# A change to a kernel

A Trainium2 kernel in Tile. Each change is traced through the code before it is run; then its result is given, and at the end why.

## The inputs

From the reference program:

~~~python
D_MODEL = 2048
BATCH = 1
SEQ = 512
DEPTH = 2
D_MIX = D_MODEL
CONV_W = D_MIX // 4
CONV_K = 3
SB_HEADS = 8
SB_HD = 128
SB_W = SB_HEADS * SB_HD
SB_BLOCK = 128
GLA_HEADS = 4
GLA_W = D_MIX - CONV_W - SB_W
GLA_DV = GLA_W // GLA_HEADS
GLA_DK = GLA_DV // 2
GLA_LR = 16
GLA_TAU = 16.0
GLA_CHUNK = 64
EPS = 1e-6
IN_SPLITS = (CONV_W,) * 4 + (SB_W,) * 4 + (GLA_HEADS * GLA_DK,) * 2 + (GLA_W,) * 2 + (GLA_LR,)
N_IN = sum(IN_SPLITS)
kernel_name = "hybrid_conv_stickbreak_gla_parallel"
_drawn_inputs = setup_inputs
def setup_inputs(seed: int = 0) -> dict:
    key = jax.random.key(seed)
    ks = jax.random.split(key, 12)
    f32 = jnp.float32
    n = lambda k, shape: jax.random.normal(k, shape, f32)
    x = n(ks[0], (BATCH, SEQ, D_MODEL))
    norm_g = 1.0 + 0.02 * n(ks[1], (DEPTH, D_MODEL))
    w_in = n(ks[2], (DEPTH, D_MODEL, N_IN)) * D_MODEL ** -0.5
    conv_w = n(ks[3], (DEPTH, CONV_K, CONV_W)) * CONV_K ** -0.5
    conv_b = 0.02 * n(ks[4], (DEPTH, CONV_W))
    sb_qn_g = 1.0 + 0.02 * n(ks[5], (DEPTH, SB_HD))
    sb_kn_g = 1.0 + 0.02 * n(ks[6], (DEPTH, SB_HD))
    gla_w_up = n(ks[7], (DEPTH, GLA_LR, GLA_HEADS * GLA_DK)) * GLA_LR ** -0.5
    gla_b_up = 0.02 * n(ks[8], (DEPTH, GLA_HEADS * GLA_DK))
    gla_on_g = 1.0 + 0.02 * n(ks[9], (DEPTH, GLA_DV))
    w_out = n(ks[10], (DEPTH, D_MIX, D_MODEL)) * (D_MIX ** -0.5) * 0.5
    return {"x": x, "norm_g": norm_g, "w_in": w_in, "conv_w": conv_w, "conv_b": conv_b,
            "sb_qn_g": sb_qn_g, "sb_kn_g": sb_kn_g, "gla_w_up": gla_w_up, "gla_b_up": gla_b_up,
            "gla_on_g": gla_on_g, "w_out": w_out}
def setup_inputs(seed=0):
    import zlib
    import numpy as np
    out = dict(_drawn_inputs(seed))
    spreads = {}
    factors = {'norm_g': 4.135,
     'conv_b': 26.472,
     'sb_qn_g': 35.278,
     'sb_kn_g': 35.661,
     'gla_b_up': 63.602,
     'gla_on_g': 64.0}
    for name, (base, spread) in spreads.items():
        noise = np.random.default_rng([zlib.crc32(name.encode()), seed]).standard_normal(out[name].shape)
        drawn = base * np.exp(spread * noise) if base else spread * noise
        out[name] = __import__('jax').numpy.asarray(drawn.astype(out[name].dtype))
    for name, factor in factors.items():
        out[name] = (out[name] * factor).astype(out[name].dtype)
    return out
~~~

## The kernel

This version passes the check below. Parts that the changes do not touch are left out, as marked.

~~~python
import concourse.bass as bass
import concourse.tile as tile
from concourse import bass_isa, mybir
from concourse._compat import with_exitstack
F32 = mybir.dt.float32
F16 = mybir.dt.float16
BF16 = mybir.dt.bfloat16
I32 = mybir.dt.int32
U8 = mybir.dt.uint8
AF = mybir.ActivationFunctionType
ALU = mybir.AluOpType
AX = mybir.AxisListType
LNEXP = "natural_log_exp_and_others"
PSUM = bass.MemoryType.PSUM
DRAM = bass.MemoryType.DRAM
P = 128
EPS = 1e-6
TAU = 16.0
XBITS = 7.0
RED = bass_isa.ReduceOp
MAGIC = 12582912.0
CV_H, CV_B, CV_C, CV_G = 0, 512, 1024, 1536
SB_Q, SB_K, SB_V, SB_G = 2048, 3072, 4096, 5120
GL_Q, GL_K, GL_V, GL_G, GL_LR = 6144, 6400, 6656, 7168, 7680
CHUNKS = ((((3, 0), (2, 512)), (3, 2)), (((0, 0), (1, 128)), (0, 1)))
SEVEN = {"gla": (), "conv0": (1,), "sb": (1,2), "conv1": (0,), "out": (2, 3, 4, 5, 6)}
@with_exitstack
def hybrid_trunk(ctx, tc, x, norm_g, w_in, conv_w, conv_b, sb_qn_g, sb_kn_g,
                 gla_w_up, gla_b_up, gla_on_g, w_out, out):
    nc = tc.nc
    V, S, G, T = nc.vector, nc.scalar, nc.gpsimd, nc.tensor
    depth, D = norm_g.shape
    seq = x.shape[1]
    KT = D // P
    NT = seq // P
    HK = KT // 2
    GW = 256
    LR = 16
    GX = GW + LR
    QK4 = HK // 2
    WT = QK4 * GX
    NG = D // GW
    const = ctx.enter_context(tc.tile_pool(name="const", bufs=1))
    stage = ctx.enter_context(tc.tile_pool(name="stage", bufs=4))
    wpool = ctx.enter_context(tc.tile_pool(name="wpool", bufs=6))
    big = ctx.enter_context(tc.tile_pool(name="big", bufs=2))
    work = ctx.enter_context(tc.tile_pool(name="work", bufs=2))
    small = ctx.enter_context(tc.tile_pool(name="small", bufs=2))
    psp = ctx.enter_context(tc.tile_pool(name="psp", bufs=3, space=PSUM))
    psz = ctx.enter_context(tc.tile_pool(name="psz", bufs=2, space=PSUM))
    psm = ctx.enter_context(tc.tile_pool(name="psm", bufs=1, space=PSUM))
    dram = ctx.enter_context(tc.tile_pool(name="dram", bufs=1, space=DRAM))
    uid = [0]
    def nm(s):
        uid[0] += 1
        return f"{s}_{uid[0]}"
    def sm(n, tag, bufs=None):
        return small.tile([P, n], F32, tag=tag, name=nm(tag), bufs=bufs)
    def wk(shape, tag, bufs=None, dt=F32):
        return work.tile(shape, dt, tag=tag, name=nm(tag), bufs=bufs)
    def newbig(tag, shape, dt):
        return big.tile(shape, dt, tag="big", name=nm(tag))
    def bank(pool, tag):
        return pool.tile([P, 512], F32, tag=tag, name=nm("ps" + tag))
    def bank2():
        return psz.tile([P, 2, 512], F32, tag="z", name=nm("psz"))
    S.preload_act_table_set(LNEXP)
    xin = x.rearrange("b s d -> (b s) d")
    xs = dram.tile([seq, D], F32, tag="xs", name="xs")
    mixd = dram.tile([KT, P, seq], F32, tag="mixd", name="mixd")
    xt = [newbig("x", [P, 2, D], F32) for _ in range(2)]
    def xload(t):
        nc.sync.dma_start(xt[t // 2][:, t % 2, :], xin[t * P:(t + 1) * P, :])
    grow = wk([4, D // 4], "e")
    nc.sync.dma_start(grow, norm_g[0].rearrange("(r c) -> r c", r=4))
    ngr = const.tile([P, depth, KT], F32, tag="ngr", name="ngr")
    S.dma_start(ngr, norm_g.rearrange("l (p k) -> p l k", k=KT))
    xload(0)
    order = tc.manual_schedule(engines={mybir.EngineType.DVE, mybir.EngineType.Activation})
    order.__enter__()
    ones = const.tile([P, 1], F32, tag="ones", name="ones")
    V.memset(ones, 1.0)
    epst = const.tile([P, 1], F32, tag="epst", name="epst")
    V.memset(epst, EPS)
    colno = wk([P, P], "th", 2)
    V.tensor_tensor_scan(colno, ones.to_broadcast([P, P]), ones.to_broadcast([P, P]), -1.0, ALU.mult, ALU.add)
    parno = wk([P, 32], "raw")
    V.transpose(parno, colno[:, :32])
    for q in range(1, 4):
        qs = slice(32 * q, 32 * q + 32)
        V.tensor_scalar(parno[qs], parno[qs], 32.0 * q, None, ALU.add)
    pno = parno[:, :1]
    ident = const.tile([P, P], F32, tag="ident", name="ident")
    V.tensor_scalar(ident, colno, pno, None, ALU.is_equal)
    LEV = [64, 32, 16, 8, 4, 2, 1, 0]
    masks = const.tile([P, len(LEV), P], U8, tag="masks", name="masks")
    def make_masks():
        bits = wk([P, 2, P], "e", dt=I32)
        V.tensor_copy(bits[:, 0, :], colno)
        V.tensor_copy(bits[:, 1, :], pno.to_broadcast([P, P]))
        V.tensor_tensor(bits[:, 0, :], bits[:, 0, :], bits[:, 1, :], ALU.bitwise_xor)
        far = bits[:, 1, :].bitcast(F32)
        V.tensor_copy(far, bits[:, 0, :])
        V.tensor_scalar(bits[:, 1, :], bits[:, 1, :], 0x7F800000, None, ALU.bitwise_and)
        for li, h in enumerate(LEV):
            V.tensor_scalar(masks[:, li, :], far, float(h), None, ALU.is_equal)
    avg = const.tile([P, 1], F32, tag="avg", name="avg")
    G.memset(avg, 1.0 / P)
    HT = P // 2
    def gains(l):
        gb = [wk([P, D // 2], "g") for _ in range(2)]
        for h in range(2):
            S.dma_start(gb[h], norm_g[l, h * (D // 2):(h + 1) * (D // 2)].partition_broadcast(P))
        return gb
    NP = depth * (12 + 4 + 1 + 1 + 2 + 1)
    prow = wk([NP, P], "e")
    base = {}
    rows = []
    r = 0
    for nm_, ap, n in (
        ("cw", conv_w.rearrange("l j (k c) -> (l j k) c", c=P), depth * 12),
        ("cb", conv_b.rearrange("l (k c) -> (l k) c", c=P), depth * 4),
        ("qn", sb_qn_g, depth),
        ("kn", sb_kn_g, depth),
        ("bu", gla_b_up.rearrange("l (k c) -> (l k) c", c=P), depth * 2),
# ... lines 126 to 130 left out
    par = const.tile([P, NP], F32, tag="par", name="par")
    def pcol(k, i):
        return par[:, base[k] + i:base[k] + i + 1]
    def allmax(src, n, tag):
        gm = sm(n, tag + "gm")
        G.partition_all_reduce(gm, src, P, RED.absmax)
        return gm
    def pow2(dst, m, lift, tag):
        c = sm(dst.shape[-1], tag + "pc")
        V.tensor_scalar(c, m, 2.0 ** -90, None, ALU.max)
        V.tensor_scalar(c.bitcast(I32), c.bitcast(I32), 0x7F800000, None, ALU.bitwise_and)
        V.tensor_scalar(dst, c, 2.0 ** lift, None, ALU.mult)
    def rsqrt(dst, src, scale, n, tag):
        r0 = sm(n, tag + "r0")
        S.activation(r0, src, AF.Ln, scale=scale, bias=epst)
        S.activation(r0, r0, AF.Exp, scale=-0.5)
        m = sm(n, tag + "rm")
        V.tensor_scalar(m, src, scale, EPS, ALU.mult, ALU.add)
        t = sm(n, tag + "rt")
        V.scalar_tensor_tensor(t, r0, -0.5, r0, ALU.mult, ALU.mult)
        V.tensor_tensor(t, t, m, ALU.mult)
        V.scalar_tensor_tensor(dst, t, 1.5, r0, ALU.add, ALU.mult)
    identb = const.tile([P, P], BF16, tag="identb", name="identb")
    V.tensor_copy(identb, ident)
    gb = []
    g3 = wk([4, 3, D // 4], "qp", 1, BF16)
    def gain_bits(i):
        S.activation(g3[:, i, :], grow, AF.Copy)
        if i < 2:
            V.tensor_tensor(grow, grow, g3[:, i, :], ALU.subtract)
    gps_ = [bank2(), bank2()]
    def spread(h):
        for a in range(2):
            r = 2 * h + a
            for i in range(3):
                T.matmul(gps_[h][:, a, :], identb[:4, r:r + 1].to_broadcast([4, P]), g3[:, i, :], start=i == 0,
                         stop=i == 2)
    def gain_copy(h):
        gb.append(wk([P, D // 2], "g"))
        S.activation(gb[h], gps_[h].rearrange("p a c -> p (a c)"), AF.Copy)
    xun = const.tile([P, depth], F32, tag="xun", name="xun")
    kg = const.tile([P, depth, P], F32, tag="kg", name="kg")
    zun = const.tile([P, depth], F32, tag="zun", name="zun")
    nzun = const.tile([P, depth], F32, tag="nzun", name="nzun")
    nbu = const.tile([P, depth, 2], F32, tag="nbu", name="nbu")
    onmax = const.tile([P, depth], F32, tag="onmax", name="onmax")
    gmx = sm(depth, "gmx")
    gain_bits(0)
    V.tensor_reduce(gmx, ngr, AX.X, ALU.max, apply_absolute_value=True)
    gps = bank(psm, "m")
    T.transpose(gps[:depth, :P], gmx, ident)
    gtop = sm(depth + 1, "gtop")
    gain_bits(1)
# ... lines 184 to 186 left out
    V.tensor_reduce(gtop[:depth, depth:], gps[:depth, :P], AX.X, ALU.max)
    V.tensor_scalar(gtop[:depth, :depth], ident[:depth, :depth], gtop[:depth, depth:], None, ALU.mult)
    T.matmul(gps[:, P:P + depth], ones[:depth].to_broadcast([depth, P]), gtop[:depth, :depth], start=True, stop=True)
    pow2(xun, gps[:, P:P + depth], -XBITS, "x")
    xsc = const.tile([P, depth], F32, tag="xsc", name="xsc")
    xub = const.tile([P, depth], F32, tag="xub", name="xub")
    V.tensor_scalar(xub, xun.bitcast(I32), 1.0, (50 - 127 - MAGIC) * 2.0 ** 23, ALU.mult, ALU.add)
    V.tensor_scalar(xsc.bitcast(I32), xun.bitcast(I32), -1.0, float(254 << 23), ALU.mult, ALU.add)
    negi = wk([P, P], "ga", dt=F16)
    V.tensor_scalar(negi, ident, -1.0, None, ALU.mult)
    cmask = const.tile([P, P], BF16, tag="cmask", name="cmask")
    V.tensor_scalar(cmask, colno, pno, -1e30, ALU.is_ge, ALU.mult)
    def layer_consts():
        pps = bank(psm, "m")
        T.transpose(pps[:, :NP], prow, ident[:NP, :NP])
        V.tensor_copy(par, pps[:, :NP])
        for l in range(depth):
            V.tensor_reduce(onmax[:, l:l + 1], pcol("on", l), AX.X, ALU.max, apply_absolute_value=True)
            V.tensor_scalar(onmax[:, l:l + 1], onmax[:, l:l + 1], float(P) ** 0.5, None, ALU.mult)
            gq = sm(2, "kg")
            V.scalar_tensor_tensor(gq[:, 0:1], pcol("qn", l), float(P) ** -0.5, pcol("kn", l), ALU.mult, ALU.mult)
            V.tensor_scalar(gq[:, 1:2], allmax(gq[:, 0:1], 1, "k"), 2.0 ** -20, None, ALU.max)
            pow2(zun[:, l:l + 1], gq[:, 1:2], -20.0, "k")
            V.tensor_scalar(nzun[:, l:l + 1], zun[:, l:l + 1], -1.0, None, ALU.mult)
            V.reciprocal(gq[:, 1:2], zun[:, l:l + 1])
            dg = wk([P, P], "e")
            V.tensor_scalar(gq[:, 0:1], gq[:, 0:1], gq[:, 1:2], 2.0 ** -10, ALU.mult, ALU.mult)
            V.tensor_scalar(dg, ident, gq[:, 0:1], None, ALU.mult)
            T.matmul(pps[:, (l + 1) * P:(l + 2) * P], ones.to_broadcast([P, P]), dg, start=True, stop=True)
            V.tensor_copy(kg[:, l, :], pps[:, (l + 1) * P:(l + 2) * P])
            V.tensor_scalar(nbu[:, l, :], par[:, base["bu"] + 2 * l:base["bu"] + 2 * l + 2], -1.0, None, ALU.mult)
    specs = []
    modes = []
    def plan(l, src, cols, seven):
        specs.append((l, src, cols))
        modes.append(seven)
    for l in range(depth):
        for n, cols in enumerate(([(GL_V, GW)], [(GL_V + GW, GW), (GL_LR, LR)], [(GL_Q, GW)], [(GL_K, GW)],
                                  [(GL_G, GW)], [(GL_G + GW, GW)])):
            plan(l, w_in, cols, n in SEVEN["gla"])
        for j in range(2):
            if j:
                for jj in range(4):
                    for n, c0 in ((2, SB_Q), (3, SB_K), (0, SB_V), (1, SB_G)):
                        plan(l, w_in, [(c0 + jj * GW, GW)], n in SEVEN["sb"])
            for n, c0 in enumerate((CV_H, CV_C, CV_G, CV_B)):
                plan(l, w_in, [(c0 + j * GW, GW)], n in SEVEN["conv1" if j else "conv0"])
        for gi in range(NG):
            plan(l, w_out, [(gi * GW, GW)], gi in SEVEN["out"])
    ratio = {}
    loaded = {}
    cursor = [0]
    def load(i):
        with tc.high_priority():
            load_(i)
    staged, peak, scales = {}, {}, {}
    def junk(n):
        return wk([P, HK * GW], "junk", 1, dt=U8)[:, :n]
    def fetch(i):
        l, src, cols = specs[i]
        staged[i] = st = []
        for h in range(2):
            s_ = stage.tile([P, HK, GW], F32, tag="st", name=nm("st"))
            c0 = cols[0][0]
            nc.sync.dma_start(
                s_, src[l, h * HK * P:(h + 1) * HK * P, c0:c0 + GW].rearrange("(k p) n -> p k n", p=P))
            st.append(s_)
        if len(cols) > 1:
            c0, w = cols[1]
            staged[i, 2] = s_ = wk([P, KT, LR], "ga")
            nc.sync.dma_start(s_, src[l, :, c0:c0 + w].rearrange("(k p) n -> p k n", p=P))
    def wmax(i, h):
        if h == 0:
            peak[i] = sm(2 + len(specs[i][2]) // 2, "wm")
        S.activation(junk(HK * GW).rearrange("p (k n) -> p k n", k=HK), staged[i][h], AF.Square,
                     accum_out=peak[i][:, h:h + 1])
        if h and len(specs[i][2]) > 1:
            S.activation(junk(KT * LR).rearrange("p (k n) -> p k n", k=KT), staged[i, 2], AF.Square,
                         accum_out=peak[i][:, 2:3])
    def wscale(i):
        l, src, cols = specs[i]
        m = sm(1, "wq")
        if i:
# ... lines 270 to 274 left out
            V.tensor_scalar(m, gm[:, 0:1], gm[:, 1:2], 2.0 ** -120, ALU.add, ALU.max)
        else:
            ps = bank(psm, "m")[:, :1]
            pk = peak.pop(i)
            for j, (a, b) in enumerate(((ones, pk[:, 0:1]), (ones, pk[:, 1:2]), (pk[:, 2:3], pk[:, 2:3]))):
                T.matmul(ps, a.to_broadcast([P, P]), b, start=j == 0, stop=j == 2)
            V.tensor_scalar(m, ps, 2.0 ** -120, None, ALU.max)
        V.tensor_scalar(m, m.bitcast(I32), 2.0 ** -24, MAGIC, ALU.mult, ALU.add)
        sc = sm(1, "ws")
        V.tensor_scalar(sc.bitcast(I32), m, -(2.0 ** 23), (MAGIC + 204) * 2.0 ** 23, ALU.mult, ALU.add)
        u = sm(1, "wu", bufs=6)
        V.tensor_scalar(u.bitcast(I32), m, 2.0 ** 23, ratio[l] if src is w_out else xub[:, l:l + 1],
                        ALU.mult, ALU.add)
        loaded[i] = ([], u)
        scales[i] = sc
    def wtile(i):
        w = wpool.tile([P, 2, WT], F16, tag="w", name=nm("w"))
        loaded[i][0].append(w)
        return w
    def wpeak0(part):
        if part == 0:
            peak[0] = sm(3, "wm0")
        if part < 2:
            ks = slice(0, HK) if part == 0 else slice(HK // 2, HK)
            n = (ks.stop - ks.start) * GW
            S.activation(junk(n).rearrange("p (k n) -> p k n", n=GW), staged[0][part][:, ks, :GW], AF.Square,
                         accum_out=peak[0][:, part:part + 1])
        else:
            V.tensor_reduce(peak[0][:, 2:3], staged[0][1][:, :HK // 2, :GW], AX.XY, ALU.max,
                            apply_absolute_value=True)
    def quarter(i, q, hl):
        n = sum(c[1] for c in specs[i][2])
        return loaded[i][0][q][:, hl, :QK4 * n].rearrange("p (k n) -> p k n", n=n)
    def staged4(i, q):
        return staged[i][q // 2][:, (q % 2) * QK4:(q % 2 + 1) * QK4, :]
    def whi0(h, q, eng):
        wtile(0)
        hi = quarter(0, 2 * h + q, 0)
        if eng is S:
            S.activation(hi, staged4(0, 2 * h + q), AF.Copy, scale=scales[0])
        else:
            V.tensor_scalar(hi, staged4(0, 2 * h + q), scales[0], None, ALU.mult)
    his = {}
    los = {}
    def whi(i, q):
        wtile(i)
        if len(specs[i][2]) > 1:
            S.activation(quarter(i, q, 0)[:, :, GW:], staged[i, 2][:, q * QK4:(q + 1) * QK4, :], AF.Copy,
                         scale=scales[i])
        his.setdefault(i, []).append(S.activation(quarter(i, q, 0)[:, :, :GW], staged4(i, q), AF.Copy, scale=scales[i]))
    def wlo(i, q):
        hi, lo = (quarter(i, q, h) for h in range(2))
        los[i] = V.scalar_tensor_tensor(lo[:, :, :GW], staged4(i, q), scales[i], hi[:, :, :GW], ALU.mult, ALU.subtract)
        if len(specs[i][2]) > 1:
            V.scalar_tensor_tensor(lo[:, :, GW:], staged[i, 2][:, q * QK4:(q + 1) * QK4, :], scales[i], hi[:, :, GW:],
                                   ALU.mult, ALU.subtract)
    def right(i):
        a, b = (staged[i][0][:, :, c * P:(c + 1) * P] for c in range(2))
        c, d = (staged[i][1][:, :, c * P:(c + 1) * P] for c in range(2))
        def part(x):
            w = wtile(i)
            hi, lo = (w[:, h, :HK * P].rearrange("p (k n) -> p k n", n=P) for h in range(2))
            his.setdefault(i, []).append(S.activation(hi, x, AF.Copy, scale=scales[i]))
            V.scalar_tensor_tensor(lo, x, scales[i], hi, ALU.mult, ALU.subtract)
# ... lines 339 to 349 left out
    def load_(i):
        with tc.issue_after(his[i - 1][min(1, len(his[i - 1]) - 1)].ins):
            for h in range(2):
                wmax(i, h)
        wscale(i)
        if modes[i]:
            right(i)
            return
        for q in range(4):
            whi(i, q)
            wlo(i, q)
    def weights():
        i = cursor[0]
        cursor[0] += 1
        if i + 2 < len(specs):
            with tc.high_priority():
                fetch(i + 2)
        if i and i + 1 < len(specs):
            load(i + 1)
        return loaded.pop(i)
# ... lines 370 to 377 left out
    def xnorm(l, t):
        tot = ssq[:, t, 0:1]
        if l:
            tot = sm(1, "xtot")
            V.tensor_reduce(tot, ssq[:, t, :], AX.X, ALU.add)
        rstd = sm(1, "xrstd")
        rsqrt(rstd, tot, 1.0 / D, 1, "x")
        rs_ = sm(1, "xrs")
        V.tensor_tensor(rs_, rstd, xsc[:, l:l + 1], ALU.mult)
        xscale[t] = rs_
    def xgain(t, h):
        xv = xt[t // 2][:, t % 2, h * (D // 2):(h + 1) * (D // 2)]
        V.scalar_tensor_tensor(xv, xv, xscale[t], gb[h], ALU.mult, ALU.mult)
    xps = {}
    def xhigh(t, h, dst):
        xv = xt[t // 2][:, t % 2, :]
        xps[t, h] = ps = bank2().rearrange("p a (k c) -> p (a k) c", c=P)
        for i in range(HK):
            k = h * HK + i
            T.matmul(ps[:, i, :], xv[:, k * P:(k + 1) * P], ident, start=i % 4 == 0, stop=True, is_transpose=True,
                     skip_group_check=True)
        S.activation(dst[0][:, h * HK:(h + 1) * HK, t, :], ps, AF.Copy)
    def xlow(t, h, dst, on_pe):
        ps = xps.pop((t, h))
        xh, xl = (a[:, h * HK:(h + 1) * HK, t, :] for a in dst)
        if not on_pe:
            V.tensor_tensor(xl, ps, xh, ALU.subtract)
            return
        for i in range(0, HK, 4):
            T.matmul(ps[:, i:i + 4, :], negi, xh[:, i:i + 4, :], start=False, stop=True, skip_group_check=True)
        S.activation(xl, ps, AF.Copy)
# ... lines 409 to 422 left out
    mix = [const.tile([P, KT, NT, P], F16, tag=f"act{i}", name=f"act{i}") for i in range(2)]
    def xsquare(t):
        S.activation(junk(D), xt[t // 2][:, t % 2, :], AF.Square, accum_out=ssq[:, t, 0:1])
# ... lines 426 to 483 left out
    def wview(w, hl, k, n):
        return w[k // QK4][:, hl, (k % QK4) * n:(k % QK4 + 1) * n]
    def project_cols():
        w, u = weights()
        ps = [bank(psp, "p") for _ in range(2)]
# ... lines 489 to 502 left out
        ps = [bank(psp, "p") for _ in range(2)]
# ... lines 504 to 514 left out
    def project_by_token(n):
        w, u = weights()
        for t in range(NT):
            o = bank(psp, "p")
            for i, (a_, part) in enumerate(((xh, 0), (xl, 0), (xh, 1))):
                for k in range(KT):
                    T.matmul(o[:, :n], a_[:, k, t, :], wview(w, part, k, n),
                             start=i == 0 and k == 0, stop=i == 2 and k == KT - 1)
            yield t, o, u
    def quarters(sums):
        def own(th, kh):
            return [a[:, kh * HK:(kh + 1) * HK, 2 * th:2 * th + 2, :] for a in mix]
        return own(0, 0), sums[1], own(0, 1), sums[0], sums[2], sums[3], own(1, 1)
# ... lines 528 to 543 left out
        def tmp(tag):
            return wk([P, 2 * P], tag, 1)
# ... lines 546 to 570 left out
    class Raw:
        unit = 1.0
        def __init__(self, dst):
            self.dst = dst
        def add(self, o, ps, s):
            V.tensor_tensor(o, ps, s, ALU.add)
        def sub(self, o, ps, s):
            V.tensor_tensor(o, ps, s, ALU.subtract)
        def first(self, ps):
            with tc.high_priority():
                S.activation(self.dst(0, 0), self.like(ps), AF.Copy)
        def last4(self, vv, ps):
            with tc.high_priority():
                V.tensor_tensor(self.dst(1, 1), self.like(vv), self.like(ps), ALU.subtract)
        def plus(self, r, c, ps, s):
            with tc.high_priority():
                V.tensor_tensor(self.dst(r, c), self.like(ps), self.like(s), ALU.add)
        def like(self, a):
            return a
    def cols7(sums, dst):
        def at(r, c):
            return dst[:, c, r * 2 * P:(r + 1) * 2 * P]
        return seven(quarters(sums), True, lambda u: Raw(at))
    class RawToks(Raw):
        def like(self, a):
            return a.rearrange("p (t c) -> p t c", c=P)
    def toks7(sums, dst):
        def at(r, c):
            return dst[:, 2 * r:2 * r + 2, c * P:(c + 1) * P]
        return seven(quarters(sums), False, lambda u: RawToks(at))
    def column_sums(pieces):
        tt = V.tensor_tensor
        for x11, x12, x21, x22 in pieces:
            tt(x22, x21, x22, ALU.subtract)
            tt(x21, x11, x21, ALU.subtract)
            tt(x11, x22, x11, ALU.subtract)
            tt(x12, x12, x11, ALU.add)
    def x_sums():
        for t in range(2):
            column_sums([(xt[0][:, t, :D // 2], xt[0][:, t, D // 2:], xt[1][:, t, :D // 2], xt[1][:, t, D // 2:])])
        where = ((1, 1), (0, 0), (1, 0), (0, 1))
        tags = iter((("g", 2), ("g", 2), ("zw", 1), ("raw", 2), ("qT", 2), ("qp", 1), ("th", 2), ("th", 2)))
        parts = {}
        for i in (0, 2, 1, 3):
            th, kh = where[i]
            for t in range(2):
                v = xt[th][:, t, kh * (D // 2):(kh + 1) * (D // 2)]
                parts[i, t] = a = wk([P, 2, D // 2], *next(tags), F16)
                S.activation(a[:, 0], v, AF.Copy)
                V.tensor_tensor(a[:, 1], v, a[:, 0], ALU.subtract)
        sums = {}
        for pair in ((0, 2), (1, 3)):
            b = newbig("s", [P, 2, 2, HK, 2, P], F16)
            for n, i in enumerate(pair):
                sums[i] = [b[:, n, hl] for hl in range(2)]
                for t in range(2):
                    for hl in range(2):
                        nc.sync.dma_start_transpose(sums[i][hl][:, :, t, :], parts[i, t][:, hl])
        return sums
    for l in range(depth):
        last = l == depth - 1
        m32 = None
        def cols(dst):
            if modes[cursor[0]]:
                u = cols7(sums, dst)
                return [dst[:, c, :] for c in range(2)], u
            return project_cols()
        def toks(tag, bufs):
            if modes[cursor[0]]:
                raw = wk([P, NT, GW], tag, bufs)
                u = toks7(sums, raw)
                return [raw[:, 2 * b:2 * b + 2, :].rearrange("p t c -> p (t c)") for b in range(2)], u, raw
            return *project_toks(), None
        def gate(mx=None):
            g = wk([P, 2, seq], "g")
            ps, u = cols(g)
            nu = sm(1, "nu")
            S.activation(nu, u, AF.Copy, scale=-1.0)
            for c in range(2):
                a = wk([P, seq], "ga")
                S.activation(a, ps[c], AF.Exp, scale=nu)
                V.tensor_scalar(a, a, 2.0 ** 62, None, ALU.min)
                S.activation(a, a, AF.Ln, bias=1.0)
                S.activation(a, a, AF.Exp, scale=-1.0)
                V.scalar_tensor_tensor(g[:, c, :], ps[c], u, a, ALU.mult, ALU.mult)
            if mx is not None:
                V.tensor_reduce(mx, g, AX.XY, ALU.max, apply_absolute_value=True)
            return g
        pmix = sm(8, "pmix")
        def mixscale(j, m, tag):
            pow2(pmix[:, j:j + 1], m, -12.0, tag)
        def spill(k, y):
            nc.sync.dma_start(mixd[k], y)
        gv = [wk([P, 2, NT, GW], "v", dt=F16) for _ in range(2)]
        gu = sm(2, "gu")
        def split_v(v, t, o):
            S.activation(v[:, 0, t, :], o, AF.Copy, scale=2.0 ** -14)
            V.scalar_tensor_tensor(v[:, 1, t, :], o, 2.0 ** -14, v[:, 0, t, :], ALU.mult, ALU.subtract)
        for t, o, u in project_by_token(GW):
            split_v(gv[0], t, o[:, :GW])
        if l == 0:
            layer_consts()
        V.tensor_scalar(gu[:, 0:1], u, 2.0 ** 35, None, ALU.mult)
        tp = bank(psm, "m")
        for t, o, u in project_by_token(GX):
            split_v(gv[1], t, o[:, :GW])
            lr = sm(LR, "lr")
            V.tensor_scalar(lr, o[:, GW:GX], u, None, ALU.mult)
            T.transpose(tp[:LR, t * P:(t + 1) * P], lr, ident)
        V.tensor_scalar(gu[:, 1:2], u, 2.0 ** 35, None, ALU.mult)
        wup = wk([LR, 2 * P], "ga")
        nc.sync.dma_start(wup, gla_w_up[l])
        lrT = wk([LR, seq], "e")
        V.tensor_copy(lrT, tp[:LR, :])
        Pc = wk([P, 2, seq], "raw")
        for p in range(2):
            gp = bank(psm, "m")
            T.matmul(gp, wup[:, p * P:(p + 1) * P], lrT, start=True, stop=True)
            bcol = par[:, base["bu"] + 2 * l + p:base["bu"] + 2 * l + p + 1]
            a = wk([P, seq], "ga")
            S.activation(a, gp, AF.Abs, bias=bcol)
            S.activation(a, a, AF.Exp, scale=-1.0)
            S.activation(a, a, AF.Ln, bias=1.0)
            r_ = wk([P, seq], "za")
            S.activation(r_, gp, AF.Relu, bias=nbu[:, l, p:p + 1], scale=-1.0)
            V.tensor_tensor(a, a, r_, ALU.add)
            for t in range(NT):
                ts_ = slice(t * P, (t + 1) * P)
                V.tensor_tensor_scan(Pc[:, p, ts_], ones.to_broadcast([P, P]), a[:, ts_], 0.0, ALU.mult, ALU.add)
        sums = None
        if any(modes[cursor[0]:cursor[0] + 30]):
            with tc.issue_after(los[cursor[0] - 1].ins):
                sums = x_sums()
        src_, tgt_ = (wk([P, 2, 2, seq], "th", 2, F16) for _ in range(2))
        att_ = wk([P, 2, 2 * seq], "qp", 1, F16)
        src16 = [[src_[:, b, i] for i in range(2)] for b in range(2)]
        tgt16 = [[tgt_[:, b, i].rearrange("p (t h c) -> p t h c", t=NT, h=2) for i in range(2)] for b in range(2)]
        att16 = [att_[:, i].rearrange("p (t h c) -> p t h c", t=NT, h=2) for i in range(2)]
        for a in src_, tgt_:
            G.memset(a, 0.0)
        nT = sm(2 * NT, "nT").rearrange("p (a t) -> p a t", a=2)
        V.tensor_scalar(nT, Pc.rearrange("p a (t c) -> p a t c", c=P)[:, :, :, P - 1], -1.0 / TAU, None, ALU.mult)
        nT01 = sm(2, "nT01")
        V.tensor_tensor(nT01, nT[:, :, 0], nT[:, :, 1], ALU.add)
        qk = []
        qku = []
        for tag in ("qT", "kT"):
            o = wk([P, 2, seq], tag)
            ps, u = cols(o)
            mx = sm(2, tag + "mx")
# ... lines 721 to 729 left out
            for c in range(2):
                S.activation(o[:, c, :], ps[c], AF.Copy, scale=s_)
            qk.append(o)
            un = sm(1, tag + "un")
# ... lines 734 to 746 left out
        def split_src(e, dst, b):
            hi, lo = (dst(a) for a in src16[b])
            S.activation(hi, e, AF.Copy)
            V.tensor_tensor(lo, e, hi, ALU.subtract)
        def split_tgt(e, b):
            for hh in range(2):
                hs = slice(hh * HT, (hh + 1) * HT)
                eh = e[hs].rearrange("p (g c) -> p g c", c=HT)
                hi, lo = (a[hs, :, hh, :] for a in tgt16[b])
                S.activation(hi, eh, AF.Copy)
                V.tensor_tensor(lo, eh, hi, ALU.subtract)
        def mm3(o, sb, ss, tb, g0, g1):
            for i, (a, b) in enumerate(((0, 0), (0, 1), (1, 0))):
                T.matmul(o, src16[sb][a][:, ss], tgt16[tb][b][:, g0:g1].rearrange("p g h c -> p (g h c)"),
                         start=i == 0, stop=i == 2)
        tsl = [slice(t * P, (t + 1) * P) for t in range(NT)]
        for p in range(2):
            Pp, q_, k_ = Pc[:, p, :], gq[:, p, :], gk[:, p, :]
            attd = wk([P, NT, 2, P], *(("zw", 1), ("raw", 2))[p])
            G.memset(attd, 0.0)
            for li, h in enumerate(LEV[:-1]):
                b = li % 2
                e = wk([P, 2, seq // 2], "e")
                def sides(a):
                    a4 = a.rearrange("p (b s j) -> p b s j", s=2, j=h)
                    return a4[:, :, 0, :], a4[:, :, 1, :]
                (P0, P1), (k0, _), (_, q1) = sides(Pp), sides(k_), sides(q_)
                e0, e1 = (e[:, i, :].rearrange("p (b j) -> p b j", j=h) for i in range(2))
                if h > 1:
                    ref = P0[:, :, h - 1:h].to_broadcast([P, seq // (2 * h), h])
                    V.tensor_tensor(e0, P0, ref, ALU.subtract)
                    V.tensor_tensor(e1, ref, P1, ALU.subtract)
                    S.activation(e, e, AF.Exp, scale=1.0 / TAU)
                    V.scalar_tensor_tensor(e0, e0, 1.0, k0, ALU.min, ALU.mult)
                    split_src(e0, lambda a: sides(a)[0], b)
                else:
                    V.tensor_tensor(e1, P0, P1, ALU.subtract)
                    S.activation(e[:, 1, :], e[:, 1, :], AF.Exp, scale=1.0 / TAU)
                    split_src(k_, lambda a: a, b)
                V.scalar_tensor_tensor(e1, e1, 1.0, q1, ALU.min, ALU.mult)
                split_tgt(e[:, 1, :], b)
                aps = bank2()[:, 0, :]
# ... lines 789 to 859 left out
                V.scalar_tensor_tensor(o_, r_, pcol("on", l), gg[p][:, hh, :], ALU.mult, ALU.mult)
                spill(12 + 2 * p + hh, o_)
        def mix_unit():
            pmx = allmax(pmix, 8, "r")
            V.tensor_reduce(pmx[:, 0:1], pmx, AX.X, ALU.max)
            ratio[l] = sm(1, "rub")
            V.tensor_scalar(ratio[l], pmx[:, 0:1].bitcast(I32), 1.0, (50 - 127 - MAGIC) * 2.0 ** 23, ALU.mult, ALU.add)
            rp = sm(1, "rpm")
            V.reciprocal(rp, pmx[:, 0:1])
            return rp
        def mix_load():
            m = [newbig("m", [P, HK, seq], F32) for _ in range(2)]
            for k0 in (0, 4, 8, 12):
                for k in range(k0, k0 + 4):
                    if k not in (2, 3, 10, 11):
                        nc.sync.dma_start(m[k // HK][:, k % HK, :], mixd[k])
            return m
        def mix_split(k, s_):
            y = m32[k // HK][:, k % HK:k % HK + 2, :]
            hi, lo = (a[:, k:k + 2].rearrange("p k t c -> p k (t c)") for a in mix)
            S.activation(hi, y, AF.Copy, scale=s_)
            V.scalar_tensor_tensor(lo, y, s_, hi, ALU.mult, ALU.subtract)
# ... lines 882 to 897 left out
        def conv_in(j, then=lambda: None, last_=lambda: None):
# ... lines 899 to 911 left out
            for c in range(2):
                ch = 2 * j + c
                def w_(i):
                    return pcol("cw", (l * 3 + i) * 4 + ch)
                V.tensor_scalar(y[:, c, :], hb[:, c, :], w_(2), pcol("cb", l * 4 + ch), ALU.mult, ALU.add)
                for d in (1, 2):
                    V.scalar_tensor_tensor(y[:, c, d:], hb[:, c, :seq - d], w_(2 - d), y[:, c, d:], ALU.mult, ALU.add)
            last_()
            return y
        def conv_out(j, y, then=lambda: None):
# ... lines 922 to 924 left out
            def limit(m):
                V.tensor_reduce(m, y, AX.XY, ALU.max, apply_absolute_value=True)
                return m
            then()
            s_ = None
            if j:
                V.tensor_scalar(bound[:, 1:2], limit(bound[:, 0:1]), loaded[cursor[0]][1], 2.0 ** 28, ALU.mult, ALU.mult)
                mixscale(j, bound[:, 1:2], "c")
                s_ = mix_unit()
            ps, u = cols(None if j else wk([P, 2, seq], "qT"))
            for c in range(2):
                V.scalar_tensor_tensor(m32[0][:, 2 + c, :] if j else y[:, c, :], ps[c], u, y[:, c, :], ALU.mult, ALU.mult)
            if not j:
                mixscale(j, limit(bound[:, 0:1]), "c")
# ... lines 939 to 942 left out
        later = []
        def go():
            if later:
                later.pop(0)()
        def attend(j, qT, kT, vh, vl, vu, g):
            th = [None, None]
            def scores(hh):
                th[hh] = wk([P, 2, 10, P], "th", 2, F16)
                for n, (qtiles, _) in enumerate(CHUNKS):
                    zw = sum((t + 1) * P for t, _ in qtiles)
                    z = bank2().rearrange("p a c -> p (a c)")
                    for t, o in qtiles:
                        for i, (a_, b_) in enumerate(((0, 0), (0, 1), (1, 0))):
                            T.matmul(z[:, o:o + (t + 1) * P], qT[:, a_, t, hh, :], kT[:, b_, :t + 1, hh, :],
                                     start=i == 0 and o % 512 == 0, stop=False, skip_group_check=True)
                        T.matmul(z[:, o + t * P:o + (t + 1) * P], identb, cmask, start=False, stop=True,
                                 skip_group_check=True)
                    a = wk([P, 896], "za")
                    parts = a.bitcast(F16)
                    a = a[:, :zw]
                    zs = zun[:, l:l + 1]
                    S.activation(a, z[:, :zw], AF.Abs, scale=zs)
                    S.activation(a, a, AF.Exp, scale=-1.0)
                    S.activation(a, a, AF.Ln, bias=1.0)
                    w = wk([P, zw], "zw", 1)
                    S.activation(w, z[:, :zw], AF.Relu, scale=zs)
                    for t, o in qtiles:
                        grow_, keep_ = (x[:, o:o + (t + 1) * P][:, ::-1] for x in (w, a))
                        V.tensor_tensor_scan(keep_, grow_, keep_, 0.0, ALU.add, ALU.add)
                    V.scalar_tensor_tensor(w, z[:, :zw], zs, a, ALU.mult, ALU.subtract)
                    S.activation(w, w, AF.Exp)
                    wh, wl = parts[:, :zw], parts[:, 896:896 + zw]
                    S.activation(wh, w, AF.Copy, scale=2.0 ** 14)
                    V.scalar_tensor_tensor(wl, w, 2.0 ** 14, wh, ALU.mult, ALU.subtract)
                    for i, part in enumerate((wh, wl)):
                        nc.sync.dma_start_transpose(th[hh][:, i, 7 * n:7 * n + zw // P, :], part)
            def values(hh):
                hs = slice(hh * P, (hh + 1) * P)
                op = bank(psm, "m").rearrange("p (t c) -> p t c", c=P)
                k = 4 + 2 * j + hh
                y = wk([P, NT, P], "e") if m32 is None else \
                    m32[k // HK][:, k % HK, :].rearrange("p (t c) -> p t c", c=P)
                for n, (qtiles, cols) in enumerate(CHUNKS):
                    at = {t: 7 * n + o // P for t, o in qtiles}
                    top, q0 = max(at), min(at)
                    for kt in range(top + 1):
                        ts_ = [t for t in cols if t >= kt]
                        first = at[ts_[0]] + kt
                        step = at[cols[1]] - at[cols[0]]
                        c0 = 2 * n + cols.index(ts_[0])
                        for i, (a_, b_) in enumerate(((vh, 0), (vh, 1), (vl, 0))):
                            T.matmul(op[:, c0:c0 + len(ts_), :], a_[:, kt, hs],
                                     th[hh][:, b_, first:first + (len(ts_) - 1) * step + 1:step, :],
                                     start=n == i == kt == 0, stop=n == 1 and i == 2 and kt == top,
                                     skip_group_check=True)
                for n, (_, cols) in enumerate(CHUNKS):
                    q0 = min(cols)
                    a = op[:, 2 * n:2 * n + 2, :]
                    V.scalar_tensor_tensor(y[:, q0:q0 + 2, :], a[:, ::-1, :] if cols[0] > cols[1] else a, vu,
                                           g[:, hh, q0 * P:(q0 + 2) * P].rearrange("p (t c) -> p t c", c=P),
                                           ALU.mult, ALU.mult)
                if m32 is None:
                    spill(k, y.rearrange("p t c -> p (t c)"))
            later.extend((lambda: scores(0), lambda: scores(1), lambda: values(0), lambda: values(1)))
        for j in range(4):
            bm = sm(2, "bm")
            qkT = []
            for gain in (None, kg[:, l, :]):
                ps, u, raw = toks("raw", 2)
                sq = sm(8, "qs")
                made = raw is not None
                raw = raw if made else wk([P, NT, GW], "raw")
                for b in range(2):
                    rb = raw[:, 2 * b:2 * b + 2, :]
                    if not made:
                        S.activation(rb, ps[b].rearrange("p (a c) -> p a c", a=2), AF.Copy)
                    e = wk([P, 2 * GW], "e")
                    S.activation(e, rb.rearrange("p a c -> p (a c)"), AF.Square)
                    V.tensor_reduce(sq[:, 4 * b:4 * b + 4], e.rearrange("p (a c) -> p a c", c=P), AX.X, ALU.add)
                u2 = sm(1, "qu2")
                V.tensor_scalar(u2, u, u, 1.0 / P, ALU.mult, ALU.mult)
                rs = sm(8, "qr")
                rsqrt(rs, sq, u2, 8, "q")
                V.tensor_scalar(rs, rs, u, None, ALU.mult)
                if gain is None:
                    r8 = raw.rearrange("p a (h c) -> p (a h) c", c=P)
                    V.tensor_tensor(r8, r8, rs.rearrange("p (a o) -> p a o", o=1).to_broadcast([P, 8, P]), ALU.mult)
                else:
                    for t in range(NT):
                        for hh in range(2):
                            rp = raw[:, t, hh * P:(hh + 1) * P]
                            V.scalar_tensor_tensor(rp, rp, rs[:, 2 * t + hh:2 * t + hh + 1], gain, ALU.mult, ALU.mult)
                top = 2.0 ** 10 if gain is None else 1.0
                parts = wk([P, 2, NT * GW], "qp", 1, F16)
                S.activation(parts[:, 0], raw.rearrange("p t c -> p (t c)"), AF.Copy, scale=top)
                V.scalar_tensor_tensor(parts[:, 1], raw.rearrange("p t c -> p (t c)"), top, parts[:, 0],
                                       ALU.mult, ALU.subtract)
                nT_ = wk([P, 2, NT, 2, P], "kT" if qkT else "qT", dt=F16)
                for i in range(2):
                    nc.sync.dma_start_transpose(nT_[:, i].rearrange("p t h c -> p (t h) c"), parts[:, i])
                qkT.append(nT_)
                go()
            ps, u, _ = toks("raw", 2)
            vhl = wk([P, 2, NT, GW], "v", dt=F16)
            vh, vl = vhl[:, 0], vhl[:, 1]
            for b in range(2):
                bs = slice(2 * b, 2 * b + 2)
                v3 = ps[b].rearrange("p (a c) -> p a c", a=2)
                S.activation(vh[:, bs, :], v3, AF.Copy, scale=2.0 ** -14)
                V.scalar_tensor_tensor(vl[:, bs, :], v3, 2.0 ** -14, vh[:, bs, :], ALU.mult, ALU.subtract)
            vu = sm(1, "vu")
            S.activation(vu, u, AF.Copy)
            go()
            g = gate(bm[:, 1:2])
            m = sm(1, "sbm")
            V.tensor_scalar(m, bm[:, 1:2], vu, 2.0 ** 28, ALU.mult, ALU.mult)
            mixscale(2 + j, m, "b")
            attend(j, *qkT, vh, vl, vu, g)
            go()
        def load_mix():
            nonlocal m32
            m32 = mix_load()
            go()
        y = conv_in(1, go, load_mix)
        s_ = conv_out(1, y, go)
        while later:
            go()
        LATE = (10, 11, 2, 3)
        for k in (0, 4, 6, 8, 12, 14, 10, 2):
            mix_split(k, s_)
        if any(modes[cursor[0]:cursor[0] + NG]):
            sums = mix_sums(s_)
        if not last:
            xt = [newbig("x", [P, 2, D], F32) for _ in range(2)]
            ssq = sm(NT * NG, "ssq").rearrange("p (t g) -> p t g", g=NG)
            gb = gains(l + 1)
        res_src = xin if l == 0 else xs
        def land(gi, dst, t, n, c0, w, ot):
            to = out[0] if last else xs
            nc.sync.dma_start(to[t * P:(t + n) * P, c0:c0 + w].rearrange("(t p) c -> p t c", p=P), dst)
            if not last:
                if ot is not None:
                    nc.sync.dma_start(xt[t // 2][:, t % 2:t % 2 + n, c0:c0 + w], dst)
        def square(gi, t, dst):
            S.activation(junk(GW), dst, AF.Square, accum_out=ssq[:, t, gi:gi + 1])
        def place(gi, t, n, c0, w, ot):
            if ot is not None:
                o = c0 - gi * GW
                return ot[:, t:t + n, o:o + w]
            return xt[t // 2][:, t % 2:t % 2 + n, c0:c0 + w]
        def finish(gi, t, n, ps, u, rt, ot):
            dst = place(gi, t, n, gi * GW, GW, ot)
            V.scalar_tensor_tensor(dst, ps.rearrange("p (a c) -> p a c", c=GW)[:, :n, :], u, rt[:, t:t + n, :],
                                   ALU.mult, ALU.add)
            land(gi, dst, t, n, gi * GW, GW, ot)
            if not last:
                for i in range(n):
                    square(gi, t + i, dst[:, i, :])
        class Residual:
            def __init__(self, gi, u, rt, ot):
                self.gi, self.unit, self.rt, self.ot = gi, u, rt, ot
            def at(self, r, c):
                return (place(self.gi, 2 * r, 2, self.gi * GW + c * P, P, self.ot),
                        self.rt[:, 2 * r:2 * r + 2, c * P:(c + 1) * P])
            def like(self, a):
                return a.rearrange("p (t c) -> p t c", c=P)
            def add(self, o, ps, s):
                V.scalar_tensor_tensor(o, ps, self.unit, s, ALU.mult, ALU.add)
            def sub(self, o, ps, s):
                V.scalar_tensor_tensor(o, ps, self.unit, s, ALU.mult, ALU.subtract)
            def first(self, ps):
                dst, r = self.at(0, 0)
                with tc.high_priority():
                    V.scalar_tensor_tensor(dst, self.like(ps), self.unit, r, ALU.mult, ALU.add)
            def last4(self, vv, ps):
                self.nu = sm(1, "nu")
                S.activation(self.nu, self.unit, AF.Copy, scale=-1.0)
                dst, r = self.at(1, 1)
                V.tensor_tensor(r, self.like(vv), r, ALU.add)
                with tc.high_priority():
                    V.scalar_tensor_tensor(dst, self.like(ps), self.nu, r, ALU.mult, ALU.add)
            def plus(self, r_, c, ps, s):
                dst, r = self.at(r_, c)
                V.tensor_tensor(r, self.like(s), r, ALU.add)
                with tc.high_priority():
                    V.scalar_tensor_tensor(dst, self.like(ps), self.unit, r, ALU.mult, ALU.add)
        for gi in range(NG):
            rt = wk([P, NT, GW], "qT")
            S.dma_start(rt, res_src[:, gi * GW:(gi + 1) * GW].rearrange("(t p) c -> p t c", p=P))
            ot = wk([P, NT, GW], "kT") if last or gi < 2 else None
            if modes[cursor[0]]:
                seven(quarters(sums), False, lambda u: Residual(gi, u, rt, ot))
# ... lines 1135 to 1140 left out
            elif gi == NG - 1:
                for t, o, u in project_by_token(GW):
                    finish(gi, t, 1, o[:, :GW], u, rt, ot)
                    if not last:
                        with tc.high_priority():
                            xprep(l + 1, t, mix)
            else:
                ps, u = project_toks(LATE if gi < 2 else ())
                for b in range(2):
                    finish(gi, 2 * b, 2, ps[b], u, rt, ot)
_INS = ["x", "norm_g", "w_in", "conv_w", "conv_b", "sb_qn_g", "sb_kn_g",
        "gla_w_up", "gla_b_up", "gla_on_g", "w_out"]
_OUTS = [((1, 512, 2048), "float32")]
def kernel(**inputs):
# ... lines 1155 to 1161 left out
    for name in _INS:
        a = _np.ascontiguousarray(inputs[name])
        arrays[f"in_{name}_dram"] = a
        args.append(nc.dram_tensor(f"in_{name}_dram", a.shape, _mybir.dt.from_np(a.dtype), kind="ExternalInput").ap())
    for i, (shape, dtype) in enumerate(_OUTS):
        dt = _mybir.dt.from_np(_np.dtype(dtype))
        args.append(nc.dram_tensor(f"out_{i}_dram", shape, dt, kind="ExternalOutput").ap())
# ... lines 1169 to 1174 left out
~~~

## The check

Each version is built for the chip and then run in the instruction-level simulator with its race detector on. The run must end, and the outputs must be finite and agree with the reference within bounds. A version can fail by a data race, a semaphore race, a deadlock, NaN or inf, wrong values, a read of memory that it has not written, or a refusal by the build. The simulator fills memory that was never written with NaN and refuses most reads of bytes that still belong to an earlier tile. Tile gives a tile its slot at its first write; tiles of one tag take their slots in the order in which the code first writes them, while other ready work may be reordered; a deadlock over slots is found when the kernel is built. The race detector takes semaphore waits and drains, with what follows from them, as order. Queue order serves between TensorE's matmuls and transposes, except in the row-tile case below; on another engine it does not order a compute instruction's write after an earlier compute instruction's read, whatever the distance. It also counts as data races, when nothing orders them, two engines on one PSUM bank and 32-partition quadrant, reads included; two matmuls from different row tiles of one tiling mode into one bank and quadrant; and two Pool instructions in which different Q7 cores both read or both write the same 16 partitions, the cores being counted from each operand's start partition. A wait on an engine's compute instruction covers its earlier compute instructions. Most reads of SBUF or PSUM bytes last written under another tensor's name are refused, padding included.

## Change 1, to the kernel above

~~~diff
--- before.py
+++ after.py
@@ -22,6 +22,7 @@
 CV_H, CV_B, CV_C, CV_G = 0, 512, 1024, 1536
 SB_Q, SB_K, SB_V, SB_G = 2048, 3072, 4096, 5120
 GL_Q, GL_K, GL_V, GL_G, GL_LR = 6144, 6400, 6656, 7168, 7680
+ORDER = (((0, SB_V), (2, SB_Q), (3, SB_K), (1, SB_G)), ((2, SB_Q), (3, SB_K), (0, SB_V), (1, SB_G)))
 CHUNKS = ((((3, 0), (2, 512)), (3, 2)), (((0, 0), (1, 128)), (0, 1)))
 SEVEN = {"gla": (), "conv0": (1,), "sb": (1,2), "conv1": (0,), "out": (2, 3, 4, 5, 6)}
 @with_exitstack
@@ -94,7 +95,14 @@
     V.tensor_scalar(ident, colno, pno, None, ALU.is_equal)
     LEV = [64, 32, 16, 8, 4, 2, 1, 0]
     masks = const.tile([P, len(LEV), P], U8, tag="masks", name="masks")
+    pick = const.tile([P, 3], F32, tag="pick", name="pick")
     def make_masks():
+        V.memset(pick, 0.0)
+        for i in range(3):
+            V.memset(pick[32 * i:32 * i + 32, i:i + 1], 1.0)
+        end = slice(96, 128)
+        V.tensor_scalar(pick[end, 1:2], pno[end], 112.0, None, ALU.is_ge)
+        V.tensor_scalar(pick[end, 0:1], pno[end], 112.0, None, ALU.is_lt)
         bits = wk([P, 2, P], "e", dt=I32)
         V.tensor_copy(bits[:, 0, :], colno)
         V.tensor_copy(bits[:, 1, :], pno.to_broadcast([P, P]))
@@ -227,7 +235,7 @@
         for j in range(2):
             if j:
                 for jj in range(4):
-                    for n, c0 in ((2, SB_Q), (3, SB_K), (0, SB_V), (1, SB_G)):
+                    for n, c0 in ORDER[min(jj, 1)]:
                         plan(l, w_in, [(c0 + jj * GW, GW)], n in SEVEN["sb"])
             for n, c0 in enumerate((CV_H, CV_C, CV_G, CV_B)):
                 plan(l, w_in, [(c0 + j * GW, GW)], n in SEVEN["conv1" if j else "conv0"])
@@ -671,21 +679,40 @@
         if l == 0:
             layer_consts()
         V.tensor_scalar(gu[:, 0:1], u, 2.0 ** 35, None, ALU.mult)
-        tp = bank(psm, "m")
+        wup = wk([P, 2 * P], "ga")
+        nc.sync.dma_start(wup, gla_w_up[l].rearrange("(o r) c -> o r c", o=1).to_broadcast([P // LR, LR, 2 * P]))
+        lr = sm(NT * LR, "lr").rearrange("p (t r) -> p t r", r=LR)
         for t, o, u in project_by_token(GX):
             split_v(gv[1], t, o[:, :GW])
-            lr = sm(LR, "lr")
-            V.tensor_scalar(lr, o[:, GW:GX], u, None, ALU.mult)
-            T.transpose(tp[:LR, t * P:(t + 1) * P], lr, ident)
+            V.tensor_scalar(lr[:, t], o[:, GW:GX], u, None, ALU.mult)
         V.tensor_scalar(gu[:, 1:2], u, 2.0 ** 35, None, ALU.mult)
-        wup = wk([LR, 2 * P], "ga")
-        nc.sync.dma_start(wup, gla_w_up[l])
-        lrT = wk([LR, seq], "e")
-        V.tensor_copy(lrT, tp[:LR, :])
+        part = wk([P, 2 * P], "e", dt=BF16)
+        wst = wk([P, 2 * P], "za", dt=BF16)
+        for i in range(3):
+            S.activation(part, wup, AF.Copy)
+            if i == 0:
+                V.tensor_scalar(wst, part, pick[:, 0:1], None, ALU.mult)
+            else:
+                V.scalar_tensor_tensor(wst, part, pick[:, i:i + 1], wst, ALU.mult, ALU.add)
+            if i < 2:
+                V.tensor_tensor(wup, wup, part, ALU.subtract)
+        stack = wk([P, NT, P // LR, LR], "e", dt=BF16)
+        for i, bs in enumerate((slice(0, 6, 2), slice(1, 6, 2), slice(6, 8))):
+            n = 3 if i < 2 else 2
+            S.activation(stack[:, :, bs, :], lr.rearrange("p t (o r) -> p t o r", o=1).to_broadcast([P, NT, n, LR]),
+                         AF.Copy)
+            if i < 2:
+                V.tensor_tensor(lr, lr, stack[:, :, i, :], ALU.subtract)
+        tp = bank(psm, "m")
+        for t in range(NT):
+            T.matmul(tp[:, t * P:(t + 1) * P], stack[:, t].rearrange("p b r -> p (b r)"), identb, start=t == 0,
+                     stop=t == NT - 1, skip_group_check=True)
+        lrT = wk([P, seq], "za", dt=BF16)
+        S.activation(lrT, tp, AF.Copy)
         Pc = wk([P, 2, seq], "raw")
         for p in range(2):
             gp = bank(psm, "m")
-            T.matmul(gp, wup[:, p * P:(p + 1) * P], lrT, start=True, stop=True)
+            T.matmul(gp, wst[:, p * P:(p + 1) * P], lrT, start=True, stop=True)
             bcol = par[:, base["bu"] + 2 * l + p:base["bu"] + 2 * l + p + 1]
             a = wk([P, seq], "ga")
             S.activation(a, gp, AF.Abs, bias=bcol)
@@ -1004,8 +1031,23 @@
                 if m32 is None:
                     spill(k, y.rearrange("p t c -> p (t c)"))
             later.extend((lambda: scores(0), lambda: scores(1), lambda: values(0), lambda: values(1)))
+        def value_group():
+            ps, u, _ = toks("raw", 2)
+            vhl = wk([P, 2, NT, GW], "v", dt=F16)
+            vh, vl = vhl[:, 0], vhl[:, 1]
+            for b in range(2):
+                bs = slice(2 * b, 2 * b + 2)
+                v3 = ps[b].rearrange("p (a c) -> p a c", a=2)
+                S.activation(vh[:, bs, :], v3, AF.Copy, scale=2.0 ** -14)
+                V.scalar_tensor_tensor(vl[:, bs, :], v3, 2.0 ** -14, vh[:, bs, :], ALU.mult, ALU.subtract)
+            vu = sm(1, "vu")
+            S.activation(vu, u, AF.Copy)
+            go()
+            return vh, vl, vu
         for j in range(4):
             bm = sm(2, "bm")
+            if j == 0:
+                vh, vl, vu = value_group()
             qkT = []
             for gain in (None, kg[:, l, :]):
                 ps, u, raw = toks("raw", 2)
@@ -1042,17 +1084,8 @@
                     nc.sync.dma_start_transpose(nT_[:, i].rearrange("p t h c -> p (t h) c"), parts[:, i])
                 qkT.append(nT_)
                 go()
-            ps, u, _ = toks("raw", 2)
-            vhl = wk([P, 2, NT, GW], "v", dt=F16)
-            vh, vl = vhl[:, 0], vhl[:, 1]
-            for b in range(2):
-                bs = slice(2 * b, 2 * b + 2)
-                v3 = ps[b].rearrange("p (a c) -> p a c", a=2)
-                S.activation(vh[:, bs, :], v3, AF.Copy, scale=2.0 ** -14)
-                V.scalar_tensor_tensor(vl[:, bs, :], v3, 2.0 ** -14, vh[:, bs, :], ALU.mult, ALU.subtract)
-            vu = sm(1, "vu")
-            S.activation(vu, u, AF.Copy)
-            go()
+            if j:
+                vh, vl, vu = value_group()
             g = gate(bm[:, 1:2])
             m = sm(1, "sbm")
             V.tensor_scalar(m, bm[:, 1:2], vu, 2.0 ** 28, ALU.mult, ALU.mult)
~~~

### Trace

**Step 1. Hunks in order.**
- `ORDER`: new constant, two orderings of four (slot number, column) pairs.
- `pick`: const tile [P, 3] F32, written at the head of `make_masks`.
- `plan` loop: for `jj == 0` the V columns are planned before Q and K.
- Low-rank gate block: `wup` becomes [P, 256] (tag "ga"), `lr` becomes [P, 64] in one tile. `part` and `stack` go in tag "e". `wst` and `lrT` go in tag "za". `tp` moves after the token loop (psm "m"), and the `gp` matmul contracts 128 rows of bf16.
- `value_group`: the V block becomes a function, called before Q/K at `j == 0` and after them otherwise.

**Step 2. Do the `pick` columns select the right rows?** After the memsets, rows 0-31 have column 0 set, rows 32-63 column 1, rows 64-95 column 2. For rows 96-127, column 1 is `pno >= 112` and column 0 is `pno < 112`. All starts are multiples of 32 and the input and output share a quadrant. Who calls `make_masks`, and when, is left out, so whether it precedes the first read is not judged. `pno` itself was already read in that function.

**Step 3. Do plan order and consumption order agree?** For `jj == 0` the plan gives V, Q, K, G with marks 0, 2, 3, 1. Consumption at `j == 0` is `value_group()`, two `toks`, then `gate`. Marked in `SEVEN["sb"]` are 1 and 2, so V and K are unmarked while Q and G are seven-product groups, and `toks` and `cols` look at `modes[cursor[0]]`. V unmarked gives a real `ps`, which `value_group` indexes. For `jj >= 1` the order Q, K, V, G stands. Columns match consumers.

**Step 4. `go()` and tag "v" in `value_group`.** At `j == 0`, `later` is empty, so the moved `go()` does nothing there. The new `vhl` is the third "v" tile of the layer after the two `gv`, as it was before, and `gv` belongs to the GLA part, which comes earlier. In later trips the `go()` positions are unchanged. This closes.

**Step 5. The broadcast load of `wup`.** The source view is [8, 16, 256] with a zero outer step, and the destination is [128, 256]. Both hold 32768 elements, and a repeated source is allowed by the Trainium skill's DMA page. Whether the builder wants equal shapes is not shown. This stays a small open risk.

**Step 6. Are the three-way splits right?** Blocks 0, 2, 4 hold the high part of `lr`, blocks 1, 3, 5 the middle, 6 and 7 the low. `wst` rows hold weight parts 0, 1, 2 in blocks 0-1, 2-3, 4-5, then 0 in block 6 and 1 in block 7. The product sum covers all pairs except low by low. Each `wst` row receives one nonzero term, so bf16 keeps it exactly. All eight blocks of `stack` are written: 3 + 3 + 2. The subtractions use `stack[:, :, i, :]`, blocks 0 and 1, the parts just rounded.

**Step 7. The `tp` bank.** Four matmuls fill columns 0-127 up to 384-511 of one bank. Only t = 0 has `start`. The Trainium skill's PSUM page says that `first_mm` clears the whole bank's bits, so t = 1..3 overwrite clear columns. The moving and stationary operands are both bf16 [128, 128]. The copy to `lrT` is exact, because each output is one bf16 value times one.

**Step 8. Slots of tag "e" and "ga".** Pools default to `bufs=2`, and `wk(..., bufs=None)` keeps that. "e": `part` and `stack` fill two slots, and both are finished before the next "e" tile. "ga": `wup`'s last accesses are in the split loop, before `a` is written for p = 0. Neither holds anything that a later tile needs.

**Step 9. Slots of tag "za".** First writes in code order are:
1. `wst = wk([P, 2 * P], "za", dt=BF16)`: slot 0.
2. `lrT = wk([P, seq], "za", dt=BF16)`: slot 1.
3. `r_ = wk([P, seq], "za")` at p = 0: needs slot 0 or 1 back.
4. `r_` at p = 1.

Who reads `wst` and `lrT` last? `T.matmul(gp, wst[:, p * P:(p + 1) * P], lrT, ...)` runs for p = 0 and p = 1, so both tiles are released only after the p = 1 matmul. Thus `r_` at p = 0 can get a slot only after the p = 1 matmul.

**Step 10. What does the p = 1 matmul wait for?** It writes `gp = bank(psm, "m")`. `psm` has `bufs=1`, so the one "m" bank must be released by the p = 0 `gp`. The readers of that are `S.activation(a, gp, AF.Abs, bias=bcol)` and `S.activation(r_, gp, AF.Relu, ...)`. The second writes the p = 0 `r_`.

The loop is therefore: `r_`(0) waits for a "za" slot, which waits for matmul(1), which waits for the "m" bank, which waits for Relu(0), which is the write of `r_`(0). Could reordering help? Every link is a data or slot dependency, and tiles of a tag are first written in code order, so no schedule breaks it.

**Step 11. Did the earlier version have the loop?** There `wup` was in "ga" and `lrT` in "e". Two "za" slots were free for `r_` at p = 0 and p = 1. In "ga", `a`(0) took the other slot, and `a`(1) waited on matmul(1), which needs no `a`(1). So the loop is new with `wst` and `lrT` in "za".

**Step 12. Remaining places.** `lr` grows by 192 bytes per slot and `pick` is 12 bytes. The total cannot be formed here. The stepped write into `stack` has three free dims and a broadcast source.

**Step 13. Weighing.** The slot cycle on "za" against the single "m" bank is certain on every schedule, already in layer 0, and it is found when the kernel is built. The shape of the `wup` load and the unseen `make_masks` call are only possible troubles. The forecast is a deadlock over slots.

Verdict before the run: it deadlocks (chance of passing: 4 in 100).

### Result

The version deadlocked.

~~~text
DeadlockException: Deadlock detected!
Tile th_139_1028 (needed by I-1031, InstMemset from kernel.py::737) is waiting for a slot of tag 'th' of pool 'work' (bufs=2); all of that tag's slots are held by th_135_1004, th_136_1007.
Tile psm_126_965 (needed by I-966, InstMatmult from kernel.py::715) is waiting for a slot of tag 'm' of pool 'psm' (bufs=1); all of that tag's slots are held by psm_123_952.
Tile za_125_958 (needed by I-959, InstActivation from kernel.py::722) is waiting for a slot of tag 'za' of pool 'work' (bufs=2); all of that tag's slots are held by za_118_929, za_121_949.
Tile s_138_1019 (needed by I-1020, InstDmaTransposeAnt from kernel.py::636) is waiting for a slot of tag 'big' of pool 'big' (bufs=2); all of that tag's slots are held by s_137_1010, x_2_88.
Tile st_301_2333 (needed by I-2334, InstDMACopy from kernel.py::259) is waiting for a slot of tag 'st' of pool 'stage' (bufs=4); all of that tag's slots are held by st_194_1338, st_215_1487, st_216_1489, st_300_2331.
Tile w_226_1511 (needed by I-1512, InstActivation from kernel.py::332) is waiting for a slot of tag 'w' of pool 'wpool' (bufs=6); all of that tag's slots are held by w_202_1354, w_203_1357, w_204_1360, w_205_1363, w_224_1505, w_225_1508.
Tile psp_229_1518 (needed by I-1543, InstMatmult from kernel.py::505) is waiting for a slot of tag 'p' of pool 'psp' (bufs=3); all of that tag's slots are held by psp_206_1366, psp_207_1367, psp_228_1517.
If the tiles on a line above must be live at the same time, raise bufs= for their tag or give some of them another tag.
  line 1202, in kernel: with _tile.TileContext(nc, schedule_with_timeline_sim=True) as tc:
~~~

## Trying a fix

Steps 9 and 10 found it: `za_118_929` is `wst`, `za_121_949` is `lrT`, `za_125_958` is `r_` at p = 0, and `psm_126_965` is the second `gp`, held off by `psm_123_952`. One of the two long-lived tiles must leave "za"; tag "e" held `lrT` before.

~~~diff
--- before.py
+++ after.py
@@ -708,5 +708,5 @@
             T.matmul(tp[:, t * P:(t + 1) * P], stack[:, t].rearrange("p b r -> p (b r)"), identb, start=t == 0,
                      stop=t == NT - 1, skip_group_check=True)
-        lrT = wk([P, seq], "za", dt=BF16)
+        lrT = wk([P, seq], "e", dt=BF16)
         S.activation(lrT, tp, AF.Copy)
         Pc = wk([P, 2, seq], "raw")
~~~

With `lrT` in "e", it takes the slot of `part`, whose last reader precedes `stack`. In "za", `wst` leaves one slot for `r_` at p = 0, so Relu(0) runs and frees the "m" bank. The tile needs 1 KiB and printed "e" tiles need 2 KiB, so space should not grow. The risks left are the unseen `make_masks` call, race checks on the new code and the changed group order. Chance of passing: 85 in 100.

The patched version passed the check.

The run confirms the cure for the check, with no part of the change given up but `lrT`'s move to "za"; nothing was run on a chip. The cause's "must leave" is too strong: a third "za" slot would also break the loop. The forecast's "printed "e" tiles need 2 KiB" fits `e = wk([P, 2 * GW], "e")`, but `part` needs only 512 bytes. The run tests the hunks together, so none is proven alone.

## Why change 1 failed

The deciding rule is Tile's slot rule: a tag's slot returns only after the last access of the tile in it, and the tag's tiles are first written in code order. A tile read by the matmuls of both trips therefore keeps its slot across the first trip's writes. Before the change `lrT` stood in "e" and `wup` in "ga", which left both "za" slots to `r_`.

On a chip. The build stops while the instructions are being ordered, so no program exists and nothing reaches a chip.

The trace in hindsight. Steps 9 and 10 decided it, and the message bears them out. Step 11 named what the earlier version had. Step 8's "Pools default to `bufs=2`" is wrong as a general statement: each pool here is given its own count, `work` has `bufs=2` and `psm` has `bufs=1`. Two slots is right for "e", "ga" and "za", so its count stands.

Steps 2 and 5 left open the call of `make_masks`, whose place is not printed, and the shape of the broadcast load. The patched version keeps both and passes, so neither stops the build or fails the check. Step 12 formed no space total; the patched version builds, so space suffices.

To carry over. When a change puts operands of a loop's matmul into a tag that the loop body also writes, count the slots left for that write, and check whether a later trip's matmul waits, through a PSUM tag with no free slot, on the instruction that needs the slot.
